# A change to a kernel

A Trainium2 kernel in raw Bass. Each change is traced through the code before it is run; then its result is given, and at the end why.

## The inputs

From the reference program:

~~~python
D_MODEL = 1024
BATCH = 1
SEQ = 256
DEPTH = 1
HEAD_DIM = 64
DSA_HEADS = 16
DSA_KV_DIM = 64
IDX_HEADS = 8
IDX_DIM = 32
DSA_TOPK = 256
NSA_HEADS = 16
NSA_KV_HEADS = 2
NSA_GROUP = NSA_HEADS // NSA_KV_HEADS
CMP_BLOCK = 32
CMP_STRIDE = 16
SEL_BLOCK = 64
SEL_TOPN = 4
WINDOW = 512
SSD_INNER = 2 * D_MODEL
SSD_HEAD_DIM = 64
SSD_HEADS = SSD_INNER // SSD_HEAD_DIM
SSD_GROUPS = 4
SSD_HPG = SSD_HEADS // SSD_GROUPS
SSD_STATE = 128
SSD_CONV_DIM = SSD_INNER + 2 * SSD_GROUPS * SSD_STATE
CONV_WIDTH = 4
SSD_CHUNK = 128
D_FF = 4 * D_MODEL
Q_BLOCK = 128
EPS = 1e-6
NEG = -1e30
IN_SPLITS = (DSA_HEADS * HEAD_DIM, DSA_KV_DIM, DSA_KV_DIM, IDX_HEADS * IDX_DIM, IDX_DIM, IDX_HEADS,
             NSA_HEADS * HEAD_DIM, 6 * NSA_KV_HEADS * HEAD_DIM, 3 * NSA_HEADS,
             SSD_INNER, SSD_CONV_DIM, SSD_HEADS, 3 * D_MODEL)
D_IN = sum(IN_SPLITS)
DEPTH_2 = 2
EPS_RMS = 1e-6
EPS_LN = 1e-5
W_CONV = D_MODEL
CONV_K = 31
W_POOL = D_MODEL
POOL_WINDOWS = (2, 4, 8, 16)
def setup_inputs(seed=0):
    out = dict(first_inputs(seed))
    for name, value in second_inputs(seed + 1).items():
        if name != "x":
            out[name + "_2"] = value
    return out
def setup_inputs(seed=0):
    import zlib
    import numpy as np
    out = dict(_drawn_inputs(seed))
    spreads = {}
    factors = {'dsa_q_norm': 8.0,
     'dsa_k_norm': 8.0,
     'nsa_q_norm': 8.0,
     'nsa_k_norm': 8.0,
     'nsa_cmp_pos': 8.0,
     'ssd_conv_b': 3.809,
     'ssd_d': 6.833,
     'ssd_norm_g': 5.202,
     'norm2_g': 3.207,
     'norm_even_2': 7.798,
     'conv_a_b_2': 61.642,
     'ln_a_g_2': 64.0,
     'ln_a_b_2': 64.0,
     'pool_b_2': 31.372,
     'pool_scale_2': 2.826,
     'norm_odd_2': 39.04,
     'conv_c_b_2': 36.08,
     'b_rg_2': 195.674,
     'b_ig_2': 64.0,
     'final_norm_2': 23.088}
    for name, (base, spread) in spreads.items():
        noise = np.random.default_rng([zlib.crc32(name.encode()), seed]).standard_normal(out[name].shape)
        drawn = base * np.exp(spread * noise) if base else spread * noise
        out[name] = jnp.asarray(drawn.astype(out[name].dtype))
    for name, factor in factors.items():
        out[name] = (out[name] * factor).astype(out[name].dtype)
    return out
~~~

## The kernel

This version passes the check below. Parts that the changes do not touch are left out, as marked.

~~~python
from contextlib import ExitStack
import concourse.bass as bass
from concourse import mybir
F32 = mybir.dt.float32
F32R = mybir.dt.float32r
ALU = mybir.AluOpType
ACT = mybir.ActivationFunctionType
AX = mybir.AxisListType
P = 128
S = 256
NT = S // P
D = 1024
# ... lines 13 to 15 left out
MARK = -3e38
TOPK = 64
SCALE = HD ** -0.5
N_CMP = 15
# ... lines 20 to 27 left out
TOK = 408
# ... lines 29 to 39 left out
PHASES = [("iq", 2, 8), ("ik", 1, 8), ("dk", 1, 8), ("kc", 1, 8), ("vc", 1, 8), ("ks", 1, 8), ("kw", 1, 8),
          ("dq", 8, 8), ("nq", 8, 8), ("xbc", 24, 8), ("sz", 16, 8), ("mg", 24, 8),
          ("br_dsa", 8, 8), ("br_nsa", 8, 8), ("br_ssd", 8, 16), ("w_out", 8, 8),
# ... lines 43 to 50 stand in the diff
WTOK, HF0 = 56, 69
WCMP = 80
RL, IDX = 96, 100
IQ, IKZ = 112, 114
XW, HST = 112, 116
# ... lines 56 to 75 stand in the diff
    keys = {0: [("cmp_mm",)], 1: [("qsq", 2)], 2: [("qap", 2), ("ksq", 3)], 3: [("qsq", 3)], 4: [("softplus",)],
            5: [("qap", 3)], 8: [("select", 0, 0)], 9: [("select", 0, 1)], 10: [("select", 0, 2)],
            11: [("select", 0, 3)]}
    for n, job in enumerate(jobs["dq"] + jobs["nq"]):
# ... lines 80 to 87 left out
    for i in range(48 + 5):
        group = []
# ... lines 90 to 94 left out
        if 1 <= i <= 4:
            group.append(("select", 1, i - 1))
        soft.append(group)
    prep = [[("btr",)], [("xtr", 0)], [("xtr", 1)], [("st", 0)], [("xtr", 2)], [("st", 1)], [("xtr", 3)],
# ... lines 99 to 110 stand in the diff
    for i in range(8):
        wide += [jobs["xbc"][3 * i], jobs["xbc"][3 * i + 1], mg[2 * i], jobs["xbc"][3 * i + 2], mg[2 * i + 1]]
    wide += jobs["sz"] + jobs["br_dsa"] + jobs["br_nsa"] + mg[16:24]
    at = 0
    for n, job in enumerate(wide):
# ... lines 116 to 122 left out
        if n >= 1 and wide[n - 1][1] == "xbc":
            out.append(("xconv", wide[n - 1][2]))
# ... lines 125 to 152 stand in the diff
            conv += 1
        if job[1] == "b_val":
            out.append(("winsum", job[2]))
# ... lines 156 to 159 left out
    for c in range(8):
        out += ([even_yb[5 + c // 2]] if c in (0, 2, 4) else []) + [("lnout", c)]
# ... lines 162 to 172 stand in the diff
            out.append(("oconv", j))
# ... lines 174 to 180 left out
    for j in range(12):
# ... lines 182 to 186 left out
        if j >= 2:
            out.append(("scanout", j - 2))
        if j < 6:
# ... lines 190 to 196 stand in the diff
    for s in order:
        starts += [s] * {name: k for name, _, k in PHASES}[s[1]]
# ... lines 199 to 211 left out
    def add(group, key, readers):
        where[key] = (group, len(turns[group]))
        turns[group].append(readers)
# ... lines 215 to 218 left out
        elif k in ("tok", "cmp_mm", "idx", "st"):
            add("score", s, "A")
        elif k in ("sA", "pA", "cbt"):
# ... lines 222 to 227 left out
        elif k in ("vcmp", "pT", "sB", "btr"):
# ... lines 229 to 235 left out
        elif k in ("norm", "acum", "ynorm"):
# ... lines 237 to 244 left out
def program(nc, x_t, w_stream, w_tok, w_cmp, cols, rows, out):
# ... lines 246 to 248 left out
    blocks, first = {}, {}
# ... lines 250 to 253 left out
        first[s], blocks[s] = at, n
# ... lines 255 to 257 left out
    milestone, used, filled_at = 0, {}, {}
# ... lines 259 to 264 left out
        filled_at[s] = milestone
    with ExitStack() as ctx:
# ... lines 267 to 271 left out
        def sem(name):
            if name not in sems:
                sems[name] = ctx.enter_context(nc.semaphore(name))
            return sems[name]
        def under(name, shape, back):
            return nc.alloc_sbuf_tensor_at(name, shape, F32R, offset=nc.sbuf_base - back)
        arena = sb("arena", [P, ARENA, S])
# ... lines 279 to 287 left out
        th = sb("th", [P, 3, S])
        sqb = sb("sqb", [P, 2, S])
        root = sb("root", [P, 2, S])
        rinv = sb("rinv", [P, S])
        kk_d = sb("kk_d", [P, 2, S])
        kk_s = sb("kk_s", [P, 2, 2, S])
        kk_w = sb("kk_w", [P, 2, 2, S])
        kk_c = sb("kk_c", [P, 2, 2, 32])
        kcr = sb("kcr", [P, 2, 2, 32])
        vcl = sb("vcl", [P, 4, P])
# ... lines 298 to 308 left out
        mean_d = sb("mean_d", [P, P])
# ... lines 310 to 332 left out
        filled = {g: sem(f"{g}_filled") for g in turns}
        gate_reads = [sum("D" in r for r in turns["proj"][:where[s][1] + 1]) for s in steps
                      if s[0] == "job" and s[1] in ("sz", "a_gate", "b_gate", "gate")]
        read = {(g, e): sem(f"{g}_read_{'act' if e == 'A' else 'dve'}") for g in turns for e in "AD"}
        w_in = [sem(f"w_in{i}") for i in range(RING)]
        def A(c, n=1):
            return arena[:, c, :] if n == 1 else arena[:, c:c + n, :]
        def R(c):
            return arena_r[c // 4][:, c % 4, :]
# ... lines 342 to 344 left out
        wcmp = flat(WCMP, 8).rearrange("p (v m e) -> p v m e", v=2, m=16)
        kcp = flat(KCP, 4)[:, 0:2 * 32 * N_CMP].rearrange("p (v m g n) -> p v m g n", v=2, m=16, g=2)
        ikz = arena[:, IKZ:IKZ + 4, :]
# ... lines 348 to 351 left out
        def col(name, i=0):
            return par[:, AT[name] + i:AT[name] + i + 1]
# ... lines 354 to 356 left out
        def slot(key):
            g, n = where[key]
            return bank[g][n % slots[g]][:, 0:256 if g == "mean" else 512]
        def turn(key):
            return where[key][1]
        def readers_done(eng, key):
            g, n = where[key]
            prev = n - slots[g]
            if prev >= 0:
                for e in turns[g][prev]:
                    eng.wait_ge(read[g, e], sum(e in r for r in turns[g][:prev + 1]))
# ... lines 368 to 385 stand in the diff
        hi_turn = {u: n + 1 for n, u in enumerate(split_units)}
# ... lines 387 to 406 left out
        def part_remainder(eng, tag, c):
            src, hi, lo, _, _ = parts[tag]
# ... lines 409 to 412 left out
        def soft(i):
# ... lines 414 to 416 left out
            t, c = u // 8, u % 8
# ... lines 418 to 440 stand in the diff
            counts, last = {}, []
            def note(semaphore):
                n = str(semaphore.name)
                counts[n] = counts.get(n, 0) + 1
                last[:] = [semaphore, counts[n]]
# ... lines 446 to 448 left out
            def link(ins):
                ins.then_inc(sem("pool_chain"), 1)
                note(sem("pool_chain"))
                settle()
# ... lines 453 to 457 left out
            pool.wait_ge(sem("zeros"), SMALL_ZEROS)
# ... lines 459 to 473 left out
            for s in steps:
# ... lines 475 to 515 left out
                        .then_inc(sem("mg_ready"), 1); note(sem("mg_ready"))
# ... lines 517 to 525 left out
                elif k == "winsum":
# ... lines 527 to 531 left out
                    src, reach, flip = bv[:, c, :], 1, 0
                    while reach < w:
                        dst = wtmp[:, flip, :]
                        lo = 2 * reach - 1
                        link(pool.tensor_tensor(dst[:, lo:272], src[:, lo:272], src[:, lo - reach:272 - reach],
                                                ALU.add))
                        src, reach, flip = dst, 2 * reach, 1 - flip
# ... lines 539 to 541 left out
                    pool.wait_ge(sem("dp_ready"), c + 1)
# ... lines 543 to 549 stand in the diff
                counts[n] = counts.get(n, 0) + 1
                last[:] = [semaphore, counts[n]]
# ... lines 552 to 554 left out
            def link(ins):
                ins.then_inc(sem("act_chain"), 1)
                note(sem("act_chain"))
                settle()
            def take(key):
                act.wait_ge(filled[where[key][0]], turn(key) + 1)
                return slot(key)
            act.preload_act_table(ACT.Sqrt)
            act.wait_ge(sem("zeros"), SMALL_ZEROS)
            ths = [0]
            for s in steps:
                k = s[0]
                if k == "norm":
                    ps = take(s)
                    act.activation(root[:, 0, :], ps, ACT.Sqrt, bias=small[:, 0:1]).then_inc(read["mean", "A"], 1); note(read["mean", "A"])
                elif k == "tok":
                    ps = take(s)
                    act.activation(tok[:, s[1], :], ps[:, 0:TOK], ACT.Copy).then_inc(read["score", "A"], 1); note(read["score", "A"])
                elif k == "softplus":
                    act.wait_ge(read["score", "A"], 2)
# ... lines 575 to 589 left out
                    act.wait_ge(sem("zeros"), ZEROS)
# ... lines 591 to 655 left out
                        act.wait_ge(sem("silu_done"), j)
# ... lines 657 to 682 left out
                elif k == "wsplit":
                    u = s[1]
                    act.wait_ge(w_in[u % RING], 16 * (u // RING + 1))
                    if hi_before[u] is not None:
                        act.wait_ge(filled["proj"], used[hi_before[u]])
                    act.activation(ring_hi[:, hi_slot[u], :, :].rearrange("p k n -> p (k n)"),
                                   ring[:, u % RING, :, :].rearrange("p k n -> p (k n)"), ACT.Copy)\
                        .then_inc(sem("w_hi_ready"), 1); note(sem("w_hi_ready"))
# ... lines 691 to 699 stand in the diff
                elif k == "ln":
                    ps = take(s)
                    act.activation(root[:, 1, :], ps, ACT.Copy).then_inc(read["mean", "A"], 1); note(read["mean", "A"])
                elif k == "lnv":
                    ps = take(s)
                    act.activation(root[:, 0, :], ps, ACT.Sqrt, bias=small[:, 1:2]).then_inc(read["mean", "A"], 1); note(read["mean", "A"])
                elif k == "lnout":
                    c = s[1]
                    act.wait_ge(sem("ln_z"), c + 1)
                    link(act.activation(A(AC + c), A(AC + c), ACT.Identity, bias=half[:, 8 + c:9 + c],
                                        scale=half[:, c:c + 1]))
                    act.activation(A(SQ + c), A(AC + c), ACT.Tanh).then_inc(sem("ln_tanh"), 1); note(sem("ln_tanh"))
                elif k == "uroot":
# ... lines 713 to 721 stand in the diff
                        act.activation(A(HF + j), ps, ACT.Identity, bias=half[:, 56 + j:57 + j],
                                       scale=col("pool_s", j)).then_inc(done, 1); note(done)
# ... lines 724 to 730 stand in the diff
                    elif name in ("dk", "kc", "vc", "ks", "kw"):
                        to = {"dk": DK, "kc": KC, "vc": VC, "ks": KS, "kw": KW}[name]
                        act.activation(A(to), ps, ACT.Copy).then_inc(done, 1); note(done)
                    elif name in ("dq", "nq"):
# ... lines 735 to 738 left out
                        act.activation(sqb[:, n % 2, :], ps, ACT.Square).then_inc(done, 1); note(done)
                    elif name in ("xbc", "xr"):
                        w = half[:, 64 + 4 * j + 3:65 + 4 * j + 3] if name == "xbc" else col("odd_cw", 4 * j + 3)
                        act.activation(A((XB if name == "xbc" else XC) + j), ps, ACT.Identity, scale=w,
                                       bias=col("ssd_cb" if name == "xbc" else "odd_cb", j)).then_inc(done, 1); note(done)
                    elif name == "mg":
# ... lines 745 to 754 stand in the diff
                            act.activation(A(VA + c), ps, ACT.Copy, scale=0.5).then_inc(done, 1); note(done)
                        else:
                            act.activation(A(TA + c), ps, ACT.Tanh, scale=0.5).then_inc(done, 1); note(done)
                    elif name == "b_val":
                        if j == 0:
                            act.wait_ge(sem("pads_ready"), 2)
                        act.activation(A(DP + j), ps, ACT.Copy)
                        act.activation(bv[:, j, 16:16 + S], ps, ACT.Copy, scale=1.0 / WINDOWS[j // 2]).then_inc(done, 1); note(done)
# ... lines 763 to 770 stand in the diff
                    elif name == "rg_ig":
                        h = j // 2
                        if j % 2 == 0:
                            act.activation(A(U2 + h), ps, ACT.Tanh, bias=half[:, 16 + h:17 + h], scale=0.5)\
                                .then_inc(done, 1); note(done)
                            settle()
                            link(act.activation(A(U2 + h), A(U2 + h), ACT.Tanh, bias=half[:, 40 + h:41 + h],
                                                scale=half[:, 40 + h:41 + h]))
# ... lines 779 to 784 left out
        def _(dve):
            counts, last = {}, []
            def note(semaphore):
                n = str(semaphore.name)
                counts[n] = counts.get(n, 0) + 1
                last[:] = [semaphore, counts[n]]
# ... lines 791 to 793 left out
            def link(ins):
                ins.then_inc(sem("dve_chain"), 1)
                note(sem("dve_chain"))
                settle()
# ... lines 798 to 805 left out
            def fill(ap, value):
                dve.memset(ap, value).then_inc(sem("zeros"), 1)
                note(sem("zeros"))
                zeros[0] += 1
# ... lines 810 to 821 left out
            dve.wait_ge(sem("zeros"), zeros[0])
# ... lines 823 to 827 left out
            for s in steps:
                k = s[0]
                settle()
# ... lines 831 to 838 stand in the diff
                    link(dve.tensor_scalar(half[:, 0:16], par[:, AT["ln_g"]:AT["ln_g"] + 16], 0.5, None, ALU.mult))
# ... lines 840 to 846 left out
                    link(dve.tensor_tensor(half[:, 52:53], col("dk_g"), col("dq_g"), ALU.mult))
# ... lines 848 to 879 stand in the diff
                    dve.wait_ge(sem("row_in"), 16)
# ... lines 881 to 1060 left out
                                             op0=ALU.add, op1=ALU.mult).then_inc(sem("silu_done"), 1); note(sem("silu_done"))
# ... lines 1062 to 1075 left out
                elif k == "uB":
# ... lines 1077 to 1088 left out
                    for cc in range(2):
                        c = 2 * hq + cc
# ... lines 1091 to 1105 stand in the diff
                    if s[1] == 0:
                        was_read(dve, ("uA", 15))
# ... lines 1108 to 1174 left out
                elif k == "job" and s[1] in ("sz", "a_gate", "b_gate", "gate"):
# ... lines 1176 to 1181 left out
                    dve.scalar_tensor_tensor(out=A(to), in0=th[:, b % 3, :], scalar=1.0, in1=slot(s)[:, 0:S],
                                             op0=ALU.add, op1=ALU.mult).then_inc(read["proj", "D"], 1)
                    note(read["proj", "D"])
                elif k == "job" and s[1] == "pool":
                    j = s[2]
                    was_read(dve, s)
# ... lines 1188 to 1194 stand in the diff
                    done = read["proj", "D"]
                    mine = sum("D" in r for r in turns["proj"][:turn(s) + 1])
                    if name == "br_dsa":
                        dve.wait_ge(sem("mg_ready"), j + 1)
                        dve.tensor_tensor(A(MGA + j), ps, A(MGA + j), ALU.mult).then_inc(done, 1); note(done)
                    elif name in ("br_nsa", "br_ssd"):
                        dve.wait_ge(sem("mg_ready"), (9 if name == "br_nsa" else 17) + j)
# ... lines 1202 to 1208 left out
                    else:
                        dve.tensor_tensor(A(XT + j), A(XT + j), ps, ALU.add).then_inc(done, 1); note(done)
                        dve.wait_ge(done, mine)
# ... lines 1212 to 1217 stand in the diff
                    _, q, c = s
                    key = ("norm", q)
# ... lines 1220 to 1222 left out
                    mm = pe.matmul(slot(key), mean_d[:, :], A((HF0 if q == 0 else HF) + c),
# ... lines 1224 to 1226 left out
                elif k == "tok":
# ... lines 1228 to 1231 left out
                    for c in range(8):
                        pe.wait_ge(sem("hf_ready"), c + 1)
                        mm = pe.matmul(slot(s)[:, 0:TOK], A(HF0 + c)[:, P * t:P * t + P], wtok[:, c, :],
# ... lines 1235 to 1246 left out
                    pe.wait_ge(sem("wcmp_in"), 16)
# ... lines 1248 to 1348 left out
                        pe.wait_ge(sem("silu_done"), 24)
# ... lines 1350 to 1372 left out
                elif k == "uA":
# ... lines 1374 to 1376 left out
                    for h in range(4):
                        n = 32 * t + 4 * hq + h
                        mm = pe.matmul(slot(s)[:, P * h:P * h + P], dta[:, n:n + 1].to_broadcast([P, P]),
                                       upper[:, :], start=True, stop=True)
                    mm.then_inc(filled["score"], 1)
                elif k == "uB":
# ... lines 1383 to 1389 left out
                    for h in range(4):
                        head = 4 * hq + h
                        o = slot(s)[64 * (h % 2):64 * (h % 2) + 64, P * (h // 2):P * (h // 2) + P]
                        mm = pe.matmul(o, xd[t][:, 64 * head:64 * head + 64], sbuf_s[:, i % 4, P * h:P * h + P],
                                       start=True, stop=(t == 0), skip_group_check=True)
                        if t == 1:
# ... lines 1396 to 1407 stand in the diff
                        pe.wait_ge(sem("econv_done"), 8)
                    for c in range(8):
                        if k == "lnv":
                            pe.wait_ge(sem("lsq_ready"), c + 1)
                        mm = pe.matmul(slot(s), mean_d[:, :], A((AC if k == "ln" else SQ) + c),
                                       start=(c == 0), stop=(c == 7))
                    mm.then_inc(filled["mean"], 1)
                elif k == "job":
                    _, name, j = s
                    n, b0 = blocks[s], first[s]
                    readers_done(pe, s)
# ... lines 1419 to 1424 stand in the diff
                            was_read(pe, ("sC", 15))
                    elif name == "br_nsa":
                        rhs = [A(NQ + c) for c in range(8)]
# ... lines 1428 to 1433 stand in the diff
                        rhs = [A(DP + 2 * (j // 2)), A(DP + 2 * (j // 2) + 1)]
# ... lines 1435 to 1440 left out
                    for c in range(n):
                        b = b0 + c
                        u = b // 8
                        if name in PLAIN:
                            if b % 8 == 0:
                                pe.wait_ge(w_in[u % RING], 16 * (u // RING + 1))
# ... lines 1447 to 1453 stand in the diff
                            w_hi, w_lo = ring_hi[:, hi_slot[u], b % 8, :], ring_lo[:, u % RING, b % 8, :]
                            hi, lo = rhs[c]
                            pe.matmul(slot(s)[:, 0:S], w_hi, hi, start=(c == 0), stop=False)
                            pe.matmul(slot(s)[:, 0:S], w_hi, lo, start=False, stop=False)
                            mm = pe.matmul(slot(s)[:, 0:S], w_lo, hi, start=False, stop=(c == n - 1))
                        if b % 8 == 7 or c == n - 1:
                            mm.then_inc(filled["proj"], 1)
def kernel(**inputs):
# ... lines 1462 to 1467 left out
    (dq, dk, dv, iq, ik, iw, nq, nkv, ng, sz, xbc, dt, mg) = [w[:, cuts[i]:cuts[i + 1]] for i in range(13)]
    kc, vc, ks, vs, kw, vw = [nkv[:, 128 * i:128 * i + 128] for i in range(6)]
# ... lines 1470 to 1473 left out
    val, glu, a_gate, b_val, b_gate = [even[:, 1024 * i:1024 * i + 1024] for i in range(5)]
    odd = a["w_in_odd_2"][0]
    weights = {
        "iq": tiles(iq), "ik": tiles(np.concatenate([ik] * 4, axis=1)), "dk": tiles(np.concatenate([dk, dk], axis=1)),
        "kc": tiles(kc), "vc": tiles(vc), "ks": tiles(ks), "kw": tiles(kw), "dq": tiles(dq), "nq": tiles(nq),
        "xbc": tiles(xbc), "sz": tiles(sz), "mg": tiles(mg),
        "br_dsa": tiles(a["w_br_dsa"][0]), "br_nsa": tiles(a["w_br_nsa"][0]), "br_ssd": tiles(a["w_br_ssd"][0]),
        "w_out": tiles(a["w_out"][0]), "ff1": tiles(a["w_ff1"][0]), "ff2": tiles(a["w_ff2"][0]),
        "val_glu": np.stack([tiles(val), tiles(glu)], axis=1).reshape(16, 8, 128, 128),
        "b_val": tiles(b_val), "b_gate": tiles(b_gate), "a_gate": tiles(a_gate),
        "pool": a["pool_w_2"][0].reshape(4, 2, 128, 2, 128).transpose(0, 3, 1, 2, 4).reshape(8, 2, 128, 128),
        "even_ya": tiles(a["w_out_even_2"][0][:D]), "even_yb": tiles(a["w_out_even_2"][0][D:]), "xr": tiles(odd[:, :1536]), "gate": tiles(odd[:, 1536:]),
        "rg_ig": np.stack([a["w_rg_2"][0], a["w_ig_2"][0]], axis=1).reshape(24, 1, 128, 128),
        "odd_out": tiles(a["w_out_odd_2"][0]),
    }
    parts = []
# ... lines 1490 to 1495 left out
    w_cmp = a["nsa_cmp_w"][0].reshape(2, 16, 2, 64, 64).transpose(2, 3, 0, 1, 4).reshape(128, 2, 16, 64)
# ... lines 1497 to 1501 left out
    columns = {
        "norm1": chunks(a["norm1_g"]), "dq_g": twice(a["dsa_q_norm"][0]), "dk_g": twice(a["dsa_k_norm"][0]),
        "nq_g": twice(a["nsa_q_norm"][0]),
        "nk_g": np.concatenate([twice(a["nsa_k_norm"][0, i]) for i in range(3)], axis=1),
        "cmp_pos": np.concatenate([pos, pos], axis=0),
        "ssd_cw": a["ssd_conv_w"][0].reshape(4, 24, 128).transpose(2, 1, 0).reshape(128, 96),
# ... lines 1508 to 1518 left out
    x_t = a["x"][0].T.reshape(8, 128, 256).transpose(1, 0, 2)
# ... lines 1520 to 1528 left out
~~~

## The check

Each version is built for the chip and then run in the instruction-level simulator with its race detector on. The run must end, and the outputs must be finite and agree with the reference within bounds. A version can fail by a data race, a semaphore race, a deadlock, NaN or inf, wrong values, a read of memory that it has not written, or a refusal by the build. The simulator fills memory that was never written with NaN and refuses most reads of bytes that still belong to an earlier tile. The race detector takes semaphore waits and drains, with what follows from them, as order. Queue order serves between TensorE's matmuls and transposes, except in the row-tile case below; on another engine it does not order a compute instruction's write after an earlier compute instruction's read, whatever the distance. It also counts as data races, when nothing orders them, two engines on one PSUM bank and 32-partition quadrant, reads included; two matmuls from different row tiles of one tiling mode into one bank and quadrant; and two Pool instructions in which different Q7 cores both read or both write the same 16 partitions, the cores being counted from each operand's start partition. A wait on an engine's compute instruction covers its earlier compute instructions. Most reads of SBUF or PSUM bytes last written under another tensor's name are refused, padding included.

## Change 1, to the kernel above

~~~diff
--- before.py
+++ after.py
@@ -43,8 +43,14 @@
           ("ff1", 32, 8), ("ff2", 8, 32), ("val_glu", 16, 8), ("b_val", 8, 8), ("b_gate", 8, 8),
           ("a_gate", 8, 8), ("pool", 8, 2), ("even_yb", 8, 8), ("even_ya", 8, 8), ("xr", 12, 8), ("gate", 12, 8),
           ("rg_ig", 24, 1), ("odd_out", 8, 12)]
-ON_VECTOR = {"br_dsa", "br_nsa", "br_ssd", "w_out", "ff2", "even_yb", "even_ya", "odd_out"}
+ON_VECTOR = {"br_dsa", "br_nsa", "br_ssd", "w_out", "ff1", "ff2", "even_yb", "even_ya", "odd_out"}
 TWICE = {"xbc", "xr", "sz", "a_gate", "b_gate", "gate"}
+LATE_TAG = {"iq": "h0u", "ik": "h0u", "val_glu": "h2u", "xr": "h3u"}
+LATE = [("job", "iq", 0), ("job", "iq", 1), ("job", "ik", 0)] + [("job", "val_glu", j) for j in range(6)] \
+    + [("job", "xr", j) for j in range(12)]
+GAIN = {"h0u": "norm1", "y": "ssd_g", "h1": "norm2", "h2u": "even_g", "h3u": "odd_g"}
+ADDED_BY = {"h1": "w_out", "h2u": "ff2", "h3u": "even_ya"}
+HF_ROUND = {0: 0, 2: 1, 3: 2, 4: 3}
 PLAIN = {"br_dsa", "br_nsa", "b_val", "pool", "rg_ig"}
 XT, HH, HL, DQ, NQ, SZ, XB, MGA, MGB, XD = 0, 8, 16, 24, 32, 40, 56, 80, 88, 96
 KCP, DK, KC, VC, KS, KW = 40, 44, 45, 46, 47, 48
@@ -56,20 +62,31 @@
 HF = 116
 FFH, FFL, FFR, FFS = 24, 56, 88, 92
 UB, VA, TA, AC, GA, GB, BV, DP, YA, YB, YAL, YBL, SQ = 24, 33, 41, 49, 57, 65, 73, 82, 90, 98, 106, 33, 114
-XC, U2, TI, GG, LA, R2, W1, LYH, LYL = 24, 36, 48, 60, 72, 84, 96, 36, 72
+XC, U2, H3L, GG, LA, W1, H3H, LYH, LYL = 24, 36, 84, 60, 72, 96, 108, 36, 72
 ARENA = 124
 def schedule():
     out = []
     jobs = {name: [("job", name, i) for i in range(n)] for name, n, _ in PHASES}
-    def squared(q, projections):
+    def squared(q, projections, tag=None):
         for c, job in enumerate(projections):
+            if tag and c >= 1:
+                out.append(("lo", tag, c - 1))
             out.extend([job, ("nsq", q, c)])
+            if tag:
+                out.append(("split", tag, c))
             if c >= 1:
                 out.append(("nsum", q, c - 1))
-        out.extend([("nsum", q, 7), ("norm", q)])
-    out += [("fills",)] + [("nsq", 0, c) for c in range(8)] + [("nsum", 0, c) for c in range(8)]
-    out += [("halves",), ("norm", 0)] + [("split", "h0", c) for c in range(8)]
-    for name in ("iq", "ik", "dk", "kc", "vc", "ks", "kw"):
+        if tag:
+            out.append(("lo", tag, 7))
+    out.append(("fills", 0))
+    for c in range(8):
+        out += [("nsq", 0, c), ("split", "h0u", c), ("nsum", 0, c), ("lo", "h0u", c)]
+    out += [("norm", 0), jobs["iq"][0], ("scale", jobs["iq"][0])] + [("hf", 0, c) for c in range(8)]
+    out += [("split", "h0", c) for c in range(8)]
+    for job in jobs["iq"][1:] + jobs["ik"]:
+        out += [job, ("scale", job)]
+    out += [("fills", 1), ("halves",)]
+    for name in ("dk", "kc", "vc", "ks", "kw"):
         out += jobs[name]
     out += [("ksq", 0), ("ksq", 1), ("cmp_in", 0), ("tok", 0), ("qsq", 0), ("cmp_in", 1), ("qap", 0), ("ksq", 2),
             ("tok", 1), ("qsq", 1), ("cmp_in", 2), ("cmp_in", 3), ("qap", 1)]
@@ -99,12 +116,19 @@
             [("st", 2)], [("xtr", 4)], [("st", 3)], [("xtr", 5)], [("xtr", 6)], [("xtr", 7)],
             [("cbt", 0)], [("cbt", 1)]]
     quads = []
-    for i in range(16 + 3):
+    for i in range(16 + 4):
         group = []
         for stage, lag in (("uA", 0), ("uE", 1), ("uB", 3)):
             if 0 <= i - lag < 16:
                 group.append((stage, i - lag))
+        if 8 <= i - 4 < 16:
+            for c in (2 * (i - 12), 2 * (i - 12) + 1):
+                group += [("ysum", c), ("lo", "y", c)]
+        if 8 <= i - 3 < 16:
+            for c in (2 * (i - 11), 2 * (i - 11) + 1):
+                group += [("ysq", c), ("split", "y", c)]
         quads.append(group)
+    quads.append([("ynorm",)])
     filler = soft + prep + quads
     mg = jobs["mg"]
     wide = []
@@ -125,28 +149,35 @@
         if 40 > n >= 2 and wide[n - 2][1] == "xbc":
             out.append(("xsilu", wide[n - 2][2]))
     out += sum(filler[at:], [])
-    out += [("ynorm",)] + [("split", "y", c) for c in range(16)]
     for c in range(8):
-        out += [jobs["br_ssd"][c], ("split", "mix", c)]
-    squared(1, jobs["w_out"])
-    out += [("split", "h1", c) for c in range(8)]
+        out += [("mgr", c), jobs["br_ssd"][c], ("split", "mix", c)]
+    squared(1, jobs["w_out"], "h1")
     for j in range(34):
         if j < 32:
             out.append(jobs["ff1"][j])
+            if j == 0:
+                out += [("nsum", 1, 7), ("norm", 1)]
+            out.append(("ffr", j))
         if 1 <= j < 33:
             out.append(("ffsq", j - 1))
         if j >= 2:
             out.append(("split", "ff", j - 2))
-    squared(2, jobs["ff2"])
-    out += [("split", "h2", c) for c in range(8)] + [("pads",)]
+    squared(2, jobs["ff2"], "h2u")
+    out.append(("pads",))
     pool, a_gate, even_yb = jobs["pool"], jobs["a_gate"], jobs["even_yb"]
     val_glu, b_val = jobs["val_glu"], jobs["b_val"]
-    first = val_glu[0:4]
+    first = val_glu[0:6]
     for i in range(8):
-        first += [b_val[i]] + val_glu[4 + 12 * i // 8:4 + 12 * (i + 1) // 8]
+        first += [b_val[i]] + val_glu[6 + 10 * i // 8:6 + 10 * (i + 1) // 8]
+    normed = {0: [("nsum", 2, 7), ("norm", 2)], 1: [("hf", 2, c) for c in range(3)],
+              2: [("hf", 2, c) for c in range(3, 6)], 3: [("hf", 2, 6), ("hf", 2, 7)]}
+    parted = {1: (0, 1, 2), 2: (3, 4, 5), 3: (6, 7)}
     conv, columns = 0, 0
     for job in first + jobs["b_gate"] + pool[0:4] + a_gate[0:4] + pool[4:8] + a_gate[4:8]:
         out.append(job)
+        if job in LATE:
+            out += normed.get(job[2], []) + [("scale", job)]
+            out += [("split", "h2", c) for c in parted.get(job[2], ())]
         columns += {"pool": 2, "b_val": 10}.get(job[1], 8)
         while conv < min(32, (columns - 12) // 10):
             out.append(("econv", conv))
@@ -162,11 +193,15 @@
         if c >= 3:
             out.append(("split", "ya", c - 3))
     out += [("split", "ya", c) for c in range(5, 8)]
-    squared(3, jobs["even_ya"])
-    out += [("split", "h3", c) for c in range(8)]
+    squared(3, jobs["even_ya"], "h3u")
     xr, rg_ig = jobs["xr"], jobs["rg_ig"]
     for j in range(12):
         out.append(xr[j])
+        if j == 0:
+            out += [("nsum", 3, 7), ("norm", 3)]
+        out.append(("scale", xr[j]))
+        if 2 <= j < 10:
+            out += [("hf", 3, j - 2), ("split", "h3", j - 2)]
         if j >= 1 and j not in (6, 10):
             out.append(("oconv", j - 1))
         if j in (5, 9):
@@ -190,7 +225,7 @@
             out.append(("lru", 6 + j))
     out += [("scan", 11), ("scanout", 10), ("scanout", 11)] + [("split", "ly", c) for c in range(12)]
     squared(4, jobs["odd_out"])
-    out.append(("store",))
+    out += [("nsum", 4, 7), ("norm", 4)] + [("hf", 4, c) for c in range(8)] + [("store",)]
     at, splits = 0, {}
     order = [s for s in out if s[0] == "job"]
     starts = []
@@ -368,18 +403,21 @@
         def was_read(eng, key, reader="A"):
             g, n = where[key]
             eng.wait_ge(read[g, reader], sum(reader in r for r in turns[g][:n + 1]))
-        parts = {"y": (lambda c: A(SZ + c), lambda c: R(XB + c), lambda c: R(XD + c), "yf_ready", "P"),
+        parts = {"h0u": (lambda c: A(XT + c), lambda c: R(DQ + c), lambda c: R(NQ + c), None, "G"),
+                 "y": (lambda c: A(XB + c), lambda c: R(SZ + c), lambda c: R(XB + c), None, "G"),
+                 "h1": (lambda c: A(XT + c), lambda c: R(XD + c), lambda c: R(XD + 8 + c), None, "G"),
+                 "h2u": (lambda c: A(XT + c), lambda c: R(YA + c), lambda c: R(YAL + c), None, "G"),
+                 "h3u": (lambda c: A(XT + c), lambda c: R(HH + c), lambda c: R(HL + c), None, "G"),
+                 "h0": (lambda c: A(HF0 + c), lambda c: R(HH + c), lambda c: R(HL + c), "hf_ready", "P"),
+                 "h2": (lambda c: A(HF + c), lambda c: R(HH + c), lambda c: R(HL + c), "hf_ready", "P"),
+                 "h3": (lambda c: A(HF + c), lambda c: R(H3H + c), lambda c: R(H3L + c), "hf_ready", "P"),
                  "mix": (lambda c: A(MGA + c), lambda c: R(HH + c), lambda c: R(HL + c), "mixf_ready", "P"),
                  "ff": (lambda c: A(FFS + c % 4), lambda c: R(FFH + c), lambda c: R(FFL + c), "ffs_ready", "D"),
                  "ya": (lambda c: A(SQ + c), lambda c: R(YA + c), lambda c: R(YAL + c), "yaf_ready", "P"),
                  "yb": (lambda c: A(GB + c), lambda c: R(YB + c), lambda c: R(YBL + c), "ybf_ready", "P"),
                  "ly": (lambda c: A(GG + c), lambda c: R(LYH + c), lambda c: R(LYL + c), "lyf_ready", "P")}
-        for q in range(4):
-            src = HF0 if q == 0 else HF
-            parts[f"h{q}"] = (lambda c, src=src: A(src + c), lambda c: R(HH + c), lambda c: R(HL + c),
-                              "hf_ready", "P")
         def source_count(tag, c):
-            return c + 1 + (8 * int(tag[1]) if tag[0] == "h" else 0)
+            return c + 1 + (8 * HF_ROUND[int(tag[1])] if tag[0] == "h" else 0)
         split_units = [s[1] for s in steps if s[0] == "wsplit"]
         hi_slot = {u: n % HIS for n, u in enumerate(split_units)}
         hi_before = {u: split_units[n - HIS] if n >= HIS else None for n, u in enumerate(split_units)}
@@ -418,23 +456,26 @@
             g = c // 4
             kk = (kk_w if kind else kk_s)[:, g, :, :]
             return t, c, kk, NQ, caus, (TOK_VW if kind else TOK_VS) + 64 * g, kind + 1
-        CONSTS, ZEROS = 5 + 4 * 16, 21
+        CONSTS, ZEROS, IKZ_ZEROS = 5 + 4 * 16, 21, 17
         SMALL_ZEROS = 14
         block = ctx.enter_context(nc.Block())
         @block.sync
         def _(sp_eng):
-            sp_eng.dma_start(arena[:, XT:XT + 8, :], x_t).then_inc(sem("x_in"), 16)
             sp_eng.dma_start(par[:, :], cols).then_inc(sem("par_in"), 16)
+            for c in range(0, 8, 2):
+                sp_eng.dma_start(arena[:, XT + c:XT + c + 2, :], x_t[:, c:c + 2, :]).then_inc(sem(f"x_in{c}"), 16)
             for u in range(n_units):
-                if u == 2:
+                if u == 8:
                     sp_eng.dma_start(wtok, w_tok).then_inc(sem("wtok_in"), 16)
+                    sp_eng.dma_start(wcmp, w_cmp).then_inc(sem("wcmp_in"), 16)
                 if u >= RING:
                     sp_eng.wait_ge(filled["proj"], used[u - RING])
                 sp_eng.dma_start(ring[:, u % RING, :, :].rearrange("p k n -> p (k n)"),
                                  w_stream[u]).then_inc(w_in[u % RING], 16)
-            sp_eng.wait_ge(sem("hf_ready"), 40)
-            sp_eng.dma_start(out, arena[:, HF:HF + 8, :]).then_inc(sem("stored"), 16)
-            sp_eng.wait_ge(sem("stored"), 16)
+            for c in range(0, 8, 2):
+                sp_eng.wait_ge(sem("hf_ready"), 8 * HF_ROUND[4] + c + 2)
+                sp_eng.dma_start(out[:, c:c + 2, :], arena[:, HF + c:HF + c + 2, :]).then_inc(sem("stored"), 16)
+            sp_eng.wait_ge(sem("stored"), 64)
         @block.gpsimd
         def _(pool):
             consts = sem("consts")
@@ -543,7 +584,6 @@
         @block.scalar
         def _(act):
             act.dma_start(row[:, :], rows).then_inc(sem("row_in"), 16)
-            act.dma_start(wcmp, w_cmp).then_inc(sem("wcmp_in"), 16)
             counts, last = {}, []
             def note(semaphore):
                 n = str(semaphore.name)
@@ -691,9 +731,22 @@
                 elif k == "split":
                     _, tag, c = s
                     src, hi, lo, ready, _ = parts[tag]
-                    act.wait_ge(sem(ready), source_count(tag, c))
-                    act.activation(hi(c), src(c), ACT.Copy).then_inc(sem(f"hi_{tag}"), 1)
-                    note(sem(f"hi_{tag}"))
+                    if tag == "h0u":
+                        if c == 0:
+                            act.wait_ge(sem("par_in"), 16)
+                        if c % 2 == 0:
+                            act.wait_ge(sem(f"x_in{c}"), 16)
+                    elif tag == "y":
+                        was_read(act, ("uB", 8 + c // 2), "D")
+                    elif tag in ADDED_BY:
+                        was_read(act, ("job", ADDED_BY[tag], c), "D")
+                    else:
+                        act.wait_ge(sem(ready), source_count(tag, c))
+                    if tag in GAIN:
+                        ins = act.activation(hi(c), src(c), ACT.Identity, scale=col(GAIN[tag], c))
+                    else:
+                        ins = act.activation(hi(c), src(c), ACT.Copy)
+                    ins.then_inc(sem(f"hi_{tag}"), 1); note(sem(f"hi_{tag}"))
                 elif k == "ynorm":
                     ps = take(s)
                     act.activation(root[:, 0, :], ps, ACT.Sqrt, bias=small[:, 3:4], scale=0.5).then_inc(read["mean", "A"], 1); note(read["mean", "A"])
@@ -713,9 +766,18 @@
                     h = s[1]
                     act.wait_ge(sem("la_ready"), h + 1)
                     act.activation(A(U2 + h), A(U2 + h), ACT.Sqrt).then_inc(sem("usqrt"), 1); note(sem("usqrt"))
+                elif k == "ffsq":
+                    j = s[1]
+                    was_read(act, ("job", "ff1", j), "D")
+                    if j >= 4:
+                        act.wait_ge(sem("lo_ff"), j - 3)
+                    act.activation(A(FFS + j % 4), A(FFR + j % 4), ACT.Square).then_inc(sem("ffs_ready"), 1); note(sem("ffs_ready"))
                 elif k == "job" and s[1] not in ON_VECTOR:
                     _, name, j = s
-                    act.wait_ge(filled["proj"], filled_at[s])
+                    if s in LATE:
+                        act.wait_ge(sem("scaled"), LATE.index(s) + 1)
+                    else:
+                        act.wait_ge(filled["proj"], filled_at[s])
                     ps = slot(s)[:, 0:S]
                     done = read["proj", "A"]
                     if name == "pool":
@@ -724,7 +786,7 @@
                     elif name == "iq":
                         act.activation(A(IQ + j), ps, ACT.Copy).then_inc(done, 1); note(done)
                     elif name == "ik":
-                        act.wait_ge(sem("zeros"), ZEROS)
+                        act.wait_ge(sem("zeros"), IKZ_ZEROS)
                         for a in range(4):
                             ins = act.activation(ikz[32 * a:32 * a + 32, a, :], ps[32 * a:32 * a + 32, :], ACT.Copy)
                         ins.then_inc(done, 1); note(done)
@@ -745,10 +807,6 @@
                         if j >= 16:
                             was_read(act, ("job", "br_nsa", j - 16), "D")
                         act.activation(A((MGA if j < 8 else MGB) + j % 8), ps, ACT.Tanh, scale=0.5).then_inc(done, 1); note(done)
-                    elif name == "ff1":
-                        if j >= 4:
-                            act.wait_ge(sem("ffs_ready"), j - 3)
-                        act.activation(A(FFR + j % 4), ps, ACT.Relu).then_inc(done, 1); note(done)
                     elif name == "val_glu":
                         c = j // 2
                         if j % 2 == 0:
@@ -763,8 +821,6 @@
                     elif name in ("sz", "a_gate", "b_gate", "gate"):
                         b = ths[0]
                         ths[0] += 1
-                        if b == 0:
-                            act.wait_ge(sem("silu_done"), 24)
                         if b >= 3:
                             act.wait_ge(read["proj", "D"], gate_reads[b - 3])
                         act.activation(th[:, b % 3, :], ps, ACT.Tanh, scale=0.5).then_inc(done, 1); note(done)
@@ -831,8 +887,8 @@
                 if k == "nsq":
                     _, q, c = s
                     h = HF0 if q == 0 else HF
-                    if q == 0 and c == 0:
-                        dve.wait_ge(sem("x_in"), 16)
+                    if q == 0 and c % 2 == 0:
+                        dve.wait_ge(sem(f"x_in{c}"), 16)
                     dve.tensor_tensor(A(h + c), A(XT + c), A(XT + c), ALU.mult).then_inc(sq, 1); note(sq)
                 elif k == "halves":
                     dve.wait_ge(sem("par_in"), 16)
@@ -848,32 +904,52 @@
                     link(dve.tensor_scalar(half[:, 53:56], par[:, AT["nk_g"]:AT["nk_g"] + 3], col("nq_g"), None,
                                            ALU.mult))
                 elif k == "norm":
-                    q = s[1]
-                    h = HF0 if q == 0 else HF
                     was_read(dve, s)
                     link(dve.reciprocal(rinv[:, :], root[:, 0, :]))
-                    g = ("norm1", "norm2", "even_g", "odd_g", "final_g")[q]
-                    for c in range(8):
-                        dve.scalar_tensor_tensor(out=A(h + c), in0=A(XT + c), scalar=col(g, c), in1=rinv[:, :],
-                                                 op0=ALU.mult, op1=ALU.mult).then_inc(sem("hf_ready"), 1)
-                        note(sem("hf_ready"))
+                elif k == "hf":
+                    _, q, c = s
+                    if q == 0:
+                        dve.wait_ge(sem("par_in"), 16)
+                    g = {0: "norm1", 2: "even_g", 3: "odd_g", 4: "final_g"}[q]
+                    dve.scalar_tensor_tensor(out=A((HF0 if q == 0 else HF) + c), in0=A(XT + c), scalar=col(g, c),
+                                             in1=rinv[:, :], op0=ALU.mult, op1=ALU.mult)\
+                        .then_inc(sem("hf_ready"), 1); note(sem("hf_ready"))
+                elif k == "lo":
+                    _, tag, c = s
+                    src, hi, lo, _, _ = parts[tag]
+                    dve.wait_ge(sem(f"hi_{tag}"), c + 1)
+                    if tag == "y":
+                        dve.wait_ge(sem("ysq_ready"), c + 1)
+                    dve.scalar_tensor_tensor(out=lo(c), in0=src(c), scalar=col(GAIN[tag], c),
+                                             in1=hi(c).bitcast(F32), op0=ALU.mult, op1=ALU.subtract)\
+                        .then_inc(sem(f"lo_{tag}"), 1); note(sem(f"lo_{tag}"))
+                elif k == "scale":
+                    job = s[1]
+                    dve.wait_ge(filled["proj"], filled_at[job])
+                    ps = slot(job)[:, 0:S]
+                    dve.tensor_tensor(ps, ps, rinv[:, :], ALU.mult).then_inc(sem("scaled"), 1); note(sem("scaled"))
+                elif k == "ffr":
+                    j = s[1]
+                    job = ("job", "ff1", j)
+                    dve.wait_ge(filled["proj"], filled_at[job])
+                    if j >= 4:
+                        dve.wait_ge(sem("ffs_ready"), j - 3)
+                    dve.scalar_tensor_tensor(out=A(FFR + j % 4), in0=slot(job)[:, 0:S], scalar=0.0, in1=rinv[:, :],
+                                             op0=ALU.max, op1=ALU.mult)\
+                        .then_inc(read["proj", "D"], 1); note(read["proj", "D"])
+                elif k == "mgr":
+                    j = s[1]
+                    dve.wait_ge(sem("mg_ready"), 17 + j)
+                    link(dve.tensor_tensor(A(MGB + j), A(MGB + j), rinv[:, :], ALU.mult))
                 elif k == "wsplit" and not on_gpsimd(s[1]):
                     remainder(dve, s[1]).then_inc(sem("w_lo_dve"), 1); note(sem("w_lo_dve"))
                 elif k == "split" and parts[s[1]][4] == "D":
                     part_remainder(dve, s[1], s[2]).then_inc(sem(f"lo_{s[1]}"), 1)
                     note(sem(f"lo_{s[1]}"))
-                elif k == "ffsq":
-                    j = s[1]
-                    was_read(dve, ("job", "ff1", j))
-                    if j >= 4:
-                        dve.wait_ge(sem("hi_ff"), j - 3)
-                    dve.tensor_tensor(A(FFS + j % 4), A(FFR + j % 4), A(FFR + j % 4), ALU.mult)\
-                        .then_inc(sem("ffs_ready"), 1); note(sem("ffs_ready"))
                 elif k == "fills":
-                    for tile in (kcr, kk_d, kk_s, kk_w, kk_c, vcl):
-                        fill(tile[:], 0.0)
-                    fill(ikz, 0.0)
-                    assert zeros[0] == ZEROS
+                    for tile in ((ikz, kk_d, kk_s), (kk_w, kk_c, kcr, vcl))[s[1]]:
+                        fill(tile if tile is ikz else tile[:], 0.0)
+                    assert zeros[0] == (IKZ_ZEROS, ZEROS)[s[1]]
                 elif k == "softplus":
                     dve.wait_ge(sem("zeros"), ZEROS)
                     was_read(dve, ("tok", 1))
@@ -1091,15 +1167,15 @@
                         ins = dve.tensor_tensor(A(XB + c)[:, P * t:P * t + P], ps[:, P * cc:P * cc + P],
                                                 A(SZ + c)[:, P * t:P * t + P], ALU.mult)
                     ins.then_inc(read["pv", "D"], 1); note(read["pv", "D"])
+                elif k == "ysq":
+                    c = s[1]
+                    if c >= 3:
+                        dve.wait_ge(sem("ysum_done"), c - 2)
+                    dve.tensor_tensor(th[:, c % 3, :], A(XB + c), A(XB + c), ALU.mult)\
+                        .then_inc(sem("ysq_ready"), 1); note(sem("ysq_ready"))
                 elif k == "ynorm":
-                    for c in range(16):
-                        dve.tensor_tensor(A(XD + c), A(XB + c), A(XB + c), ALU.mult).then_inc(sem("ysq_ready"), 1); note(sem("ysq_ready"))
                     was_read(dve, s)
                     link(dve.reciprocal(rinv[:, :], root[:, 0, :]))
-                    for c in range(16):
-                        dve.scalar_tensor_tensor(out=A(SZ + c), in0=A(XB + c), scalar=col("ssd_g", c),
-                                                 in1=rinv[:, :], op0=ALU.mult, op1=ALU.mult)\
-                            .then_inc(sem("yf_ready"), 1); note(sem("yf_ready"))
                 elif k == "econv":
                     c, eighth = s[1] // 8 * 2, s[1] % 8
                     sums = (bank["score"] + bank["turn"] + bank["pv"])[c // 2]
@@ -1188,7 +1264,7 @@
                     dve.scalar_tensor_tensor(out=A(GB + j), in0=A(HF + j), scalar=0.5, in1=A(GB + j),
                                              op0=ALU.mult, op1=ALU.mult)\
                         .then_inc(sem("ybf_ready"), 1); note(sem("ybf_ready"))
-                elif k == "job" and s[1] in ON_VECTOR:
+                elif k == "job" and s[1] in ON_VECTOR and s[1] != "ff1":
                     _, name, j = s
                     dve.wait_ge(filled["proj"], filled_at[s])
                     ps = slot(s)[:, 0:S]
@@ -1212,6 +1288,7 @@
         @block.tensor
         def _(pe):
             pe.wait_ge(sem("zeros"), SMALL_ZEROS)
+            seen = set()
             for s in steps:
                 k = s[0]
                 if k == "nsum":
@@ -1396,12 +1473,14 @@
                             mm = pe.matmul(o, hst[:, 64 * head:64 * head + 64], sbuf_t[:, i % 2, P * h:P * h + P],
                                            start=False, stop=True, skip_group_check=True)
                     mm.then_inc(sem("pv_done"), 1)
-                elif k == "ynorm":
-                    readers_done(pe, s)
-                    for c in range(16):
-                        pe.wait_ge(sem("ysq_ready"), c + 1)
-                        mm = pe.matmul(slot(s), mean_d[:, :], A(XD + c), start=(c == 0), stop=(c == 15))
-                    mm.then_inc(filled["mean"], 1)
+                elif k == "ysum":
+                    c = s[1]
+                    key = ("ynorm",)
+                    if c == 0:
+                        readers_done(pe, key)
+                    pe.wait_ge(sem("ysq_ready"), c + 1)
+                    pe.matmul(slot(key), mean_d[:, :], th[:, c % 3, :], start=(c == 0), stop=(c == 15),
+                              skip_group_check=True).then_inc(filled["mean"] if c == 15 else sem("ysum_done"), 1)
                 elif k in ("ln", "lnv"):
                     readers_done(pe, s)
                     if k == "ln":
@@ -1419,6 +1498,11 @@
                     tag = {"br_ssd": "y", "w_out": "mix", "ff1": "h1", "ff2": "ff", "val_glu": "h2", "b_val": "h2",
                            "b_gate": "h2", "a_gate": "h2", "even_yb": "yb", "even_ya": "ya", "xr": "h3", "gate": "h3",
                            "odd_out": "ly"}.get(name, "h0")
+                    if s in LATE:
+                        tag = LATE_TAG[name]
+                    fresh = tag not in seen
+                    if name not in PLAIN:
+                        seen.add(tag)
                     if name == "br_dsa":
                         rhs = [A(DQ + c) for c in range(8)]
                         if j == 0:
@@ -1428,6 +1512,7 @@
                         if j == 0:
                             was_read(pe, ("sC", 47))
                     elif name == "b_val":
+                        pe.wait_ge(sem("hf_ready"), 8 * HF_ROUND[2] + 8)
                         rhs = [A(HF + c) for c in range(8)]
                     elif name == "pool":
                         pe.wait_ge(sem("dp_ready"), 2 * (j // 2) + 2)
@@ -1447,7 +1532,7 @@
                             mm = pe.matmul(slot(s)[:, 0:S], ring[:, u % RING, b % 8, :], rhs[c],
                                            start=(c == 0), stop=(c == n - 1))
                         else:
-                            if j == 0:
+                            if fresh:
                                 pe.wait_ge(sem(f"lo_{tag}"), c + 1)
                             if b % 8 == 0:
                                 pe.wait_ge(sem("w_lo_pool" if on_gpsimd(u) else "w_lo_dve"), lo_turn[u])
~~~

### Trace

1. Hunks in order.
- Constants: `ff1` joins `ON_VECTOR`. `LATE`, `LATE_TAG`, `GAIN`, `ADDED_BY` and `HF_ROUND` are new, and the arena offsets H3H=108 and H3L=84 appear.
- `schedule`: raw splits (`h0u`, `h1`, `h2u`, `h3u`, `y`) go before the norms. `scale`, `hf`, `lo`, `ffr`, `mgr`, `ysq` and `ysum` steps are added.
- `parts`: new sources and places, and `source_count` by round.
- sync: x arrives in four DMAs on `x_in{c}`, wtok and wcmp go at u == 8, and the store is in four parts.
- ACT: `split` waits and gains change, `ffsq` moves here, LATE jobs wait on `scaled`, `ik` waits for 17 zeros, and the `silu_done` wait before the first `th` write goes.
- DVE: `norm` is only the reciprocal. `hf`, `lo`, `scale` (in place in PSUM), `ffr`, `mgr` and `ysq` into `th` are new.
- PE: `ysum`, the `seen`/`fresh` waits, the LATE tags, and an `hf_ready` wait for `b_val`.

2. Start of the run. DVE `nsq` 0, 2, 4, 6 wait `x_in{c}` for 16, each covering two chunks. ACT `split h0u` waits `par_in` at c = 0 and the same x semaphores. DVE `lo` waits `hi_h0u` for c+1. h0u lies at R(24..31) and R(32..39), HF0 at 69..76, and wtok starts at 56. PE for `iq` 0 waits `lo_h0u` 1..8. These are raised before the `iq` job in the DVE list, so no cycle appears.

3. First LATE jobs. The list is `[("norm", 0), jobs["iq"][0], ("scale", jobs["iq"][0])]`. ACT meets `norm` 0 and raises mean_read_act, then waits `scaled` for 1. DVE passes `was_read(dve, s)`, takes the reciprocal, and `scale` raises `scaled`. `iq` 1 and `ik` 0 need 2 and 3. The in-place `tensor_tensor` has one PSUM input and one SBUF input and writes fp32, which the Trainium skill's PSUM page permits. ACT reads after `scaled`, and PE reuses the slot after ACT's read. This closes.

4. Zero fills. `fills` 0 fills ikz, kk_d and kk_s and asserts 17; `fills` 1 covers the remaining four tiles and asserts 21. ACT `ik` needs only ikz, hence 17. The 14 small fills plus 3 make 17, and 4 more make 21. The old list of seven tiles gave the same 21, so the counts agree.

5. y path. Is `th` overwritten while PE still reads it? At i = 11 the group has `ysq` 0 and 1. At i = 12 it has `ysum` 0 and 1 with `lo` 0 and 1, then `ysq` 2 and 3. `ysq` 3 waits `ysum_done` for 1, raised by `ysum` 0, which is earlier in PE's list. At i = 19 `ysum` 14 and 15 finish, and c = 15 raises mean_filled. `lo y` c writes XB+c in place after `hi_y` c+1 and `ysq_ready` c+1, so both earlier readers are done. `split y` c waits for uB number 8 + c//2, which is t = 1 of the same chunk, so both halves are present. This closes.

6. The removed `silu_done` 24 wait. If `xsilu` passes its tanh through `th`, the first `sz` job may now write a slot that DVE still reads. The lines for `xsilu` are left out, so this stays open and carries no verdict.

7. `mgr`. DVE waits `mg_ready` 17+j, multiplies MGB+j by rinv, links, then `br_ssd` reads it. rinv is y's at this point, since `ynorm` precedes and `norm` 1 comes after `w_out`. A per-token scale commutes with the projection, so this is sound.

8. h1 and ff1. h1 lies at R(96..103) and R(104..111), clear of FFH 24..55, FFL 56..87, FFR 88..91 and FFS 92..95. The list is `ff1` 0, `nsum` 1 7, `norm` 1, `ffr` 0. `ff1` is in `ON_VECTOR`, so ACT does nothing at the job step and goes on to `norm` 1. DVE does nothing for `ff1` at the job step either, because of `s[1] != "ff1"`, and `ffr` follows `norm`. `ffr` j ≥ 4 waits `ffs_ready` j-3, which is FFR slot j-4 squared. ACT `ffsq` j waits `lo_ff` j-3, so FFS slot j-4 is free. This closes.

9. h2u. Hi is at 90..97 and lo at 106..113, over dead FFR, FFS and h1 bytes: every ff2 job needs all of ff's lows, and ff1 has been issued and finished before it on PE. XT+c is waited through `ADDED_BY`. PE can run `val_glu` 0 once `lo_h2u` reaches 8.

10. Is the norm reached by ACT before the job that depends on it, as in step 3? For `val_glu` 0 the list comes from `out.append(job)`, then `out += normed.get(job[2], []) + [("scale", job)]`, with `normed[0] = [("nsum", 2, 7), ("norm", 2)]`. The order is therefore job, nsum, norm, scale.
- ACT walks `for s in steps`, with `k = s[0]` directly followed by `if k == "norm"`. At the job step `val_glu` is not in `ON_VECTOR`, and `if s in LATE` gives `act.wait_ge(sem("scaled"), LATE.index(s) + 1)`. The index is 3, so it waits for 4.
- `scaled` stands at 3 after iq 0, iq 1 and ik 0. The only increment is in DVE's `scale` step.
- DVE reaches `("norm", 2)` first, and its `was_read(dve, s)` waits for the mean_read_act count that includes this turn.
- That increment rides on ACT's `act.activation(root[:, 0, :], ps, ACT.Sqrt, ...)` in ACT's `norm` branch, which is after the blocked job step in ACT's stream.
ACT waits for DVE's `scale`, DVE waits for ACT's `norm`, and neither moves.

11. Can anything break the cycle? PE finishes `val_glu` 0 and `nsum` 2 7, raising proj_filled and mean_filled, but neither raises `scaled` or the ACT read count. The overview says each engine has its own instruction stream, and the skill's PSUM page makes ScalarE's queue strict FIFO, so ACT cannot take the later activation first. The count in `was_read` is exact over the turns up to this norm, so earlier mean reads do not supply it. The printed lines after `squared(4, ...)` gather jobs for the weight splits; lines 199 to 211 are left out, and nothing printed moves a norm before its job.

12. The same form recurs for q = 3: `out.append(xr[j])`, then at j == 0 `nsum` 3 7 and `norm` 3, then `scale`. ACT would wait `scaled` for 10 before its own `norm` 3. That is a second instance of the same cycle, never reached.

13. Weighing. The `th` question in step 6 is earlier in the run but rests on unseen lines and is only possible. The cycle in step 10 holds on every schedule: ACT at `val_glu` 0 and DVE at `norm` 2 wait on each other. The forecast is a deadlock in the second layer's first late projection.

Verdict before the run: it deadlocks (chance of passing: 4 in 100).

### Result

The version deadlocked.

~~~text
DeadlockException: Deadlock detected!
simulate(): machine quiescent with 20 timeline(s) still parked — deadlock:
  core 0 I-1200: parked on SemWait { wait: SyncWait { sync_type: semaphore, id: 131, ant_name: Some("w_hi_ready"), wait_mode: sem_ge_imm, wait_value: Some(180), wait_reg: None }, receive_overhead_ns: 35 }
  core 0 I-14229: parked on SemWait { wait: SyncWait { sync_type: semaphore, id: 105, ant_name: Some("proj_read_act"), wait_mode: sem_ge_imm, wait_value: Some(89), wait_reg: None }, receive_overhead_ns: 12 }
  core 0 I-3193: parked on SemWait { wait: SyncWait { sync_type: semaphore, id: 159, ant_name: Some("scaled"), wait_mode: sem_ge_imm, wait_value: Some(4), wait_reg: None }, receive_overhead_ns: 8 }
[cut]
~~~

## Trying a fix

Step 10's cycle: I-3193 holds `scaled` at 4, `val_glu` 0's count. `proj_read_act` 89 is that job's unread turn, after 88 earlier ScalarE readers; `w_hi_ready` 180 likely queues behind it. The rest is cut. Both norms, step 12's included, must precede their jobs.

~~~diff
--- before.py
+++ after.py
@@ -170,5 +170,6 @@
     for i in range(8):
         first += [b_val[i]] + val_glu[6 + 10 * i // 8:6 + 10 * (i + 1) // 8]
-    normed = {0: [("nsum", 2, 7), ("norm", 2)], 1: [("hf", 2, c) for c in range(3)],
+    out += [("nsum", 2, 7), ("norm", 2)]
+    normed = {1: [("hf", 2, c) for c in range(3)],
               2: [("hf", 2, c) for c in range(3, 6)], 3: [("hf", 2, 6), ("hf", 2, 7)]}
     parted = {1: (0, 1, 2), 2: (3, 4, 5), 3: (6, 7)}
@@ -197,7 +198,7 @@
     xr, rg_ig = jobs["xr"], jobs["rg_ig"]
     for j in range(12):
-        out.append(xr[j])
         if j == 0:
             out += [("nsum", 3, 7), ("norm", 3)]
+        out.append(xr[j])
         out.append(("scale", xr[j]))
         if 2 <= j < 10:
~~~

`nsum` 7 needs only the squares before it, so ACT's `norm` and DVE's reciprocal finish before ACT waits on `scaled`. `scale` then raises 4 and later 10. No count or place changes, and the late products still start from the raw splits. The remaining risk is a fault that the deadlock hid: the later layers never ran, and the weight splits' placement is left out. Chance of passing: 71 in 100.

The patched version deadlocked.

~~~text
DeadlockException: Deadlock detected!
simulate(): machine quiescent with 12 timeline(s) still parked — deadlock:
  Core 0: ACT waits for DVE, DVE waits for ACT.
  Core 0: ACT is stuck at I-3222 (Activation, kernel.py:816): scaled (Sem159) is 6 and must be >= 7. DVE I-6668 (TensorTensor, kernel.py:931) would add 1, but comes 16 instructions after I-6639, where DVE is stuck; 14 more instructions would add to it.
  Core 0: DVE is stuck at I-6639 (EventSemaphore, just before kernel.py:1190): proj_read_act (Sem105) is 91 and must be >= 92. ACT I-3222 (Activation, kernel.py:816) would add 1, but ACT is stuck at it; 92 more instructions would add to it.
  Core 0: SP is stuck at I-493 (DMACopy, kernel.py:474): proj_filled (Sem100) is 198 and must be >= 199. PE I-14316 (Matmult, kernel.py:1533) would add 1, but comes 8 instructions after I-14308, where
~~~

### A second try, on top of the first

The first fault is gone: `scaled` passed 4 and reached 6, so three late `val_glu` jobs were read. A hidden cycle shows. ACT at `val_glu` 3 needs 7. DVE, before that `scale`, wants `proj_read_act` 92, which is 88 earlier readers plus four, so `val_glu` 3's own read. Line 1190 is left out; it likely belongs to `econv` 0, whose channel pair covers `val_glu` 0 to 3. After `val_glu` 2 `columns` is 24 and `(24 - 12) // 10` is 1, so `econv` 0 stands before job 3. Routing that read through DVE's `scale` set this off. `econv` 0 has to follow `scale` of `val_glu` 3. Holding it only there keeps the later pacing. `oconv` follows its own `scale`. The SP line is cut.

~~~diff
--- before.py
+++ after.py
@@ -181,5 +181,5 @@
             out += [("split", "h2", c) for c in parted.get(job[2], ())]
         columns += {"pool": 2, "b_val": 10}.get(job[1], 8)
-        while conv < min(32, (columns - 12) // 10):
+        while job not in val_glu[0:3] and conv < min(32, (columns - 12) // 10):
             out.append(("econv", conv))
             conv += 1
~~~

After `val_glu` 3 `columns` is 32, so `econv` 0 and 1 come out together behind its `scale`, and ACT can raise `proj_read_act` to 92 first. `econv` 8, the next pair, needs 102 columns, past the last late `val_glu`, and all 32 are still issued at the old places. The risk is what never ran: the third late round, hidden `oconv` waits and arena reuse. Chance of passing: 66 in 100.

The patched version passed the check.

The run confirms both orders in the simulator; the patched version was not run on a chip. It cures both cycles, but no run tested the `xr` hunk alone. "must precede their jobs" is too strong: ACT's read has to follow its `norm`. That DVE's reciprocal finishes before ACT waits on `scaled` is false: only ACT's `norm` stands ahead of that wait, and the reciprocal may come during it. PE gives up starting `val_glu` 0 and `xr` 0 before the last mean product. "all 32 are still issued at the old places" is false: `econv` 0 moved one job. That `econv` 0 needs the read of `val_glu` 3 was inferred, since line 1190 is left out; the pass after the move bears it out.

## Why change 1 failed

The deciding rule is in the code: each engine walks `steps` in order, and two streams whose semaphore waits cross never move. ScalarE and VectorE queues are strict FIFO by the Trainium skill's PSUM page, so a chip would hang too. Before the change ACT's step for `val_glu` waited for `filled["proj"]`, not for a DVE step placed after that job, and the norm stood ahead of its jobs.

The same protection had covered `econv` 0. Standing before `val_glu` 3 was harmless while ACT could read that job without a DVE step placed after `econv` 0. Once the read waits for `scaled`, a DVE step that needs the read has to come after that job's `scale`.

The trace in hindsight. The forecast was right. Step 10 decided it, with the exact wait value, 4. One detail is wrong: step 9 names only FFR, FFS and h1 bytes under h2u, but its low part at 106..113 also covers 112 and 113, which lie past h1 in the range that starts at `XW`; this does not touch the verdict. Step 11 notes that lines 199 to 211 are left out; the result supports its reading. Step 12 names the same cycle at `xr` 0, wait value 10; no run reached it unpatched, and the patched version puts that norm first. Step 6 rested on left-out lines; the patched version has the same removed `silu_done` wait and passed the check, which settles that doubt for the simulator only. The trace did not examine `econv` 0, placed before `val_glu` 3 and its `scale`; the second run stopped on the cycle there.

To carry over. When an evacuation on one engine starts to wait for another engine's scaling step, walk both streams in schedule order and check that everything the scaling engine waits for from the waiting engine, up to and including that scaling step, stands ahead of the new wait. This takes in other steps on the scaling engine that wait for those evacuations.
